# A change to a kernel

A Trainium2 kernel in raw Bass. Each change is traced through the code before it is run; then its result is given, and at the end why.

## The inputs

From the reference program:

~~~python
D_MODEL = 1024
BATCH = 1
SEQ = 512
DEPTH = 2
CHUNK = 64
N_EVEN = (DEPTH + 1) // 2
N_ODD = DEPTH // 2
EPS = 1e-6
POOL_WIDTH = D_MODEL // 2
POOL_WINDOWS = (2, 4, 8, 16)
POOL_N_GROUPS = len(POOL_WINDOWS)
POOL_GROUP = POOL_WIDTH // POOL_N_GROUPS
ATT_HEAD_DIM = 64
ATT_HEADS = (D_MODEL // 2) // ATT_HEAD_DIM
ATT_WIDTH = ATT_HEADS * ATT_HEAD_DIM
ATT_PREV_CHUNKS = 8
REL_CLIP = 256
MIX_IN = POOL_WIDTH + 3 * ATT_WIDTH
MIX_OUT = POOL_WIDTH + ATT_WIDTH
SSM_EXPAND = 2
SSM_D_INNER = SSM_EXPAND * D_MODEL
SSM_HEAD_DIM = 64
SSM_HEADS = SSM_D_INNER // SSM_HEAD_DIM
SSM_GROUPS = 8
SSM_HEADS_PER_GROUP = SSM_HEADS // SSM_GROUPS
SSM_D_STATE = 128
SSM_D_CONV = 4
SSM_CONV_DIM = SSM_D_INNER + 2 * SSM_GROUPS * SSM_D_STATE
SSM_IN = SSM_D_INNER + SSM_CONV_DIM + SSM_HEADS
DT_MIN = 0.001
DT_MAX = 0.1
MOE_GROUPS = 4
MOE_EXPERTS_PER_GROUP = 8
MOE_EXPERTS = MOE_GROUPS * MOE_EXPERTS_PER_GROUP
MOE_TOP_K = 2
MOE_D_FF = D_MODEL // 8
N_EVEN_2 = (DEPTH + 1) // 2
def setup_inputs(seed=0):
    out = dict(first_inputs(seed))
    for name, value in second_inputs(seed + 1).items():
        if name != "x":
            out[name + "_2"] = value
    return out
def setup_inputs(seed=0):
    import zlib
    import numpy as np
    out = dict(_drawn_inputs(seed))
    spreads = {}
    factors = {'pool_scale': 3.438,
     'rel_bias': 4.537,
     'ssm_conv_b': 5.634,
     'ssm_norm_w': 2.728,
     'moe_b_group': 6.864,
     'moe_b_expert': 6.677,
     'ev_q_norm_2': 8.0,
     'ev_k_norm_2': 8.0,
     'ev_v_norm_2': 3.865,
     'od_a_re_2': 64.0,
     'od_log_dt_2': 18.171,
     'od_b_re_2': 29.136,
     'od_b_im_2': 28.168,
     'od_c_re_2': 29.672,
     'od_c_im_2': 29.168,
     'ffn_conv_b_2': 3.437,
     'od_a_im_2': 6.325}
    for name, (base, spread) in spreads.items():
        noise = np.random.default_rng([zlib.crc32(name.encode()), seed]).standard_normal(out[name].shape)
        drawn = base * np.exp(spread * noise) if base else spread * noise
        out[name] = __import__('jax').numpy.asarray(drawn.astype(out[name].dtype))
    for name, factor in factors.items():
        out[name] = (out[name] * factor).astype(out[name].dtype)
    return out
~~~

## The kernel

This version passes the check below. Parts that the changes do not touch are left out, as marked.

~~~python
from contextlib import ExitStack
import concourse.bass as bass
from concourse import mybir
F32 = mybir.dt.float32
F32R = mybir.dt.float32r
I32 = mybir.dt.int32
ACT = mybir.ActivationFunctionType
ALU = mybir.AluOpType
AX = mybir.AxisListType
P = 128
SEQ = 512
D = 1024
KD = D // P
# ... lines 14 to 19 left out
HEADS = 8
HD = 64
REL_CLIP = 256
SSM_G = 8
SSM_H = 32
SSM_INNER = 2048
EXPERTS = 32
GROUPS = 4
# ... lines 28 to 53 left out
        self.unit, self.pair, self.bank = 0, 0, 0
# ... lines 55 to 61 left out
    plan = Plan()
# ... lines 63 to 121 left out
class Engine:
    def __init__(self, eng, chain):
        self.e, self.chain = eng, chain
# ... lines 125 to 127 left out
    def wait(self, sem, events=1):
        entry = self._entry(sem)
        entry[0] += events
        self.e.wait_ge(sem, entry[1] + entry[0])
# ... lines 132 to 136 left out
    def link(self, ins):
        ins.then_inc(self.chain, 1)
        self.wait(self.chain)
# ... lines 140 to 143 left out
        self.engine, self.times, self.per = engine, times, per
# ... lines 145 to 169 left out
    at, n = {}, 0
    for name, _, size in COLUMN_VECTORS:
        at[name] = n
# ... lines 173 to 177 left out
def build(nc, t, out):
    plan = make_plan()
# ... lines 180 to 182 left out
    def sb(name, shape, dt=F32, where=None):
        return (where or ctx).enter_context(nc.sbuf_tensor(name, shape, dt))
# ... lines 185 to 188 left out
    HH = sb("HH", [P, KD, SEQ], F32R)
    r = ExitStack()
    HL = sb("HL", [P, KD, SEQ], F32R, r)
# ... lines 192 to 201 left out
    IDENT = sb("IDENT", [P, P])
    ONES = sb("ONES", [P, P])
# ... lines 204 to 212 left out
    SQ = sb("SQ", [P, 2, SEQ])
    RSTD = sb("RSTD", [P, SEQ])
# ... lines 215 to 218 left out
    DT_W = sb("DT_W", [P, KD, SSM_H], F32, r)
    DT_ROW = sb("DT_ROW", [P, 2, SSM_H], F32, r)
    D_ROW = sb("D_ROW", [P, SSM_H], F32, r)
# ... lines 222 to 228 left out
    FG_W = sb("FG_W", [P, KD, HEADS])
    FG_B = sb("FG_B", [P, HEADS])
# ... lines 231 to 240 left out
    STRIP = sb("STRIP", [P, HEADS, SEQ], F32, r)
    GAP0 = sb("GAP0", [P, 40 * 256 - HEADS * SEQ], F32, r)
# ... lines 243 to 250 left out
    STRIP_ = sb("STRIP_", [P, HEADS, SEQ], F32, r)
# ... lines 252 to 263 left out
    r2 = region()
    BRAW = sb("BRAW", [P, 2, S5_TILES, S5_C], F32, r2)
    BB_PR = sb("BB_PR", [P, 4, S5_TILES, S5_C], F32, r2)
    BB_NEW = sb("BB_NEW", [P, 2, S5_TILES, S5_C], F32, r2)
    r2.close()
    r2 = region()
    TAB = sb("TAB", [P, 2, S5_TILES, S5_IDX], F32, r2)
# ... lines 271 to 273 left out
    TURN_PR = sb("TURN_PR", [P, 4, S5_N], F32, r2)
    TURN_NEW = sb("TURN_NEW", [P, 2, 2, 4, S5_N], F32, r2)
    r2.close()
# ... lines 277 to 279 left out
    r2 = region()
    IN_PLACE = sb("IN_PLACE", [P, 2 * NT, P], F32R, r2)
    IN_SLOT = sb("IN_SLOT", [P, 2 * NT, PAIRS], F32R, r2)
    r2.close()
# ... lines 284 to 292 left out
    GATE = sb("GATE", [P, 12, NT, EPG], F32, r)
    ESEL = sb("ESEL", [P, NT, GROUPS, EPG], F32, r)
    MASK = sb("MASK", [P, 2, NT, EXPERTS], F32, r)
    BOTH = sb("BOTH", [P, NT, EXPERTS], F32, r)
# ... lines 297 to 311 left out
    r.close()
    r = region()
    G = sb("G", [P, 2 * SSM_G, SEQ], F32, r)
# ... lines 315 to 322 stand in the diff
    DECAY = sb("DECAY", [P, 2, TRI], F32, r)
    ACS_ROW = sb("ACS_ROW", [P, 2, SEQ], F32, r)
    DT = sb("DT", [P, NT, SSM_H], F32, r)
# ... lines 326 to 331 stand in the diff
    VA = sb("VA", [P, NT, HALF], F32, r)
    VSQ = sb("VSQ", [P, NT, HALF], F32, r)
    Q1 = sb("Q1", [P, 4, SEQ], F32, r)
    K1 = sb("K1", [P, 4, SEQ], F32, r)
    V1 = sb("V1", [P, NT, HALF], F32, r)
    S1 = sb("S1", [P, 2, TRI], F32, r)
    PT1 = sb("PT1", [P, 2, TRI], F32, r)
    SPAT = sb("SPAT", [P, 4, P], F32, r)
# ... lines 340 to 347 stand in the diff
    MINUS_HEAD = sb("MINUS_HEAD", [P, HEADS, P], F32R, r)
    VR = sb("VR", [P, 16], F32, r)
    AROW = sb("AROW", [S5_TILES, 2, P], F32, r)
# ... lines 351 to 376 left out
    r2 = region()
    CRAW = sb("CRAW", [P, 2, KD, 2, S5_P], F32, r2)
    r2.close()
# ... lines 380 to 394 left out
    PLACE_AT = SQ[:, 1, 0:P]
    OWNER = SQ[:, 0, :].rearrange("p (s e) -> p s e", e=EXPERTS)
    LOGIT_ROW = TMP[:, 0, :]
    SHIFT_W = RSTD[:, 0:KD * (GROUPS + EXPERTS)].rearrange("p (k n) -> p k n", k=KD)
    SHIFT_B = RSTD[:, KD * (GROUPS + EXPERTS):(KD + 1) * (GROUPS + EXPERTS)]
# ... lines 400 to 408 left out
    acs_dram = nc.dram_tensor("acs_scratch", (SSM_H, SEQ), F32, kind="Internal").ap()
# ... lines 410 to 414 left out
    bank_ready = sem("bank_ready")
    bank_free = [sem(f"bank_free{i}") for i in range(4)]
    consts_ready = sem("consts_ready")
# ... lines 418 to 424 left out
    sq_ready, sq_used, var_ready, root_ready = sem("sq_ready"), sem("sq_used"), sem("var_ready"), sem("root_ready")
    pre_ready, hi_ready, h_ready = sem("pre_ready"), sem("hi_ready"), sem("h_ready")
# ... lines 427 to 440 left out
    def mm3(o, wh, wl, xh, xl, start, stop):
        nc.tensor.matmul(o, wh, xh, start=start, stop=False)
        nc.tensor.matmul(o, wh, xl, start=False, stop=False)
        return nc.tensor.matmul(o, wl, xh, start=False, stop=stop)
# ... lines 445 to 451 stand in the diff
            for k in range(tiles):
# ... lines 453 to 458 stand in the diff
        pe.e.wait_ge(split_ready, off + (u + 1))
        for k in range(KD):
            pe.e.wait_ge(h_ready, h + k + 1)
            for m in range(2):
                c = (k * 2 + m) * P
                ins = mm3(pair[:, m, :], WH[:, s, c:c + P], WL[:, s, c:c + P], HH[:, k, :], HL[:, k, :], k == 0, k == KD - 1)
        ins.then_inc(unit_done, 1)
    def last_unit(pe, u, pair):
        s = u % 2
        pe.e.wait_ge(split_ready, u + 1)
        for k in range(KD):
            for m in range(2):
                c = (k * 2 + m) * P
                ins = mm3(pair[:, m, :], WH[:, s, c:c + P], WL[:, s, c:c + P], HH[:, k, :], HL[:, k, :], k == 0, k == KD - 1)
# ... lines 473 to 475 left out
    def unit_tokens(pe, u, pair, ahead_of_last=None):
        s = u % 2
        pe.e.wait_ge(split_ready, u + 1)
        for tt in range(NT):
# ... lines 480 to 482 left out
            for k in range(KD):
                c, a = slice(k * 256, k * 256 + 256), slice(tt * P, tt * P + P)
                ins = mm3(o, HH[:, k, a], HL[:, k, a], WH[:, s, c], WL[:, s, c], k == 0, k == KD - 1)
        ins.then_inc(unit_done, 1)
    def full_pair(eng, u, p, off=0):
        eng.e.wait_ge(unit_done, off + (u + 1))
        return PAIR[p % 2]
    hh = lambda k: HH[:, k, :]
    hl = lambda k: HL[:, k, :]
    def mod(layer, c, k):
        at = (layer * 6 + c) * KD + k
        return MOD[:, at:at + 1]
    def col(name, i):
        at = col_at[name] + i
# ... lines 497 to 507 left out
    def ada_bank(q):
        for name, first, n in (("ada", 0, 1), ("ada_second", 1, 1), ("ada_mixin", 2, 3), ("ada_last", 5, 1), ("ada_norm1", 9, 3)):
            if first <= q < first + n:
                return plan.b[name] + q - first
    def dve_ada(dve, first, last):
        for n in range(first, last):
# ... lines 514 to 526 left out
    def pe_ada(pe, q, o=None):
# ... lines 528 to 531 left out
        for m in range(KD):
            ins = nc.tensor.matmul(o[:, m:m + 1], ada_sum(q)[:, m * P:m * P + P], ONES[:, 0:1], start=True, stop=True)
# ... lines 534 to 541 left out
        at = col_at["ada_b"] + q * KD
# ... lines 543 to 552 left out
    def load_unit(sp, first, second, off=0, u=None):
# ... lines 554 to 557 left out
        if u >= 2 or not isinstance(off, int):
            sp.wait_ge(split_ready, off + (u - 1))
# ... lines 560 to 669 left out
        pool, link = engine.e, engine.link
# ... lines 671 to 698 left out
    def split_unit(pool, u, off=0):
        s = u % 2
        pool.wait_ge(landed[s], off * 16 + landed_count(u))
        if u >= 2 or not isinstance(off, int):
            pool.wait_ge(unit_done, off + (u - 1))
        pool.tensor_tensor(TURN[:, s:s + 1], ONES[:, 0:1], ONES[:, 0:1], ALU.mult)
        pool.tensor_scalar(WH[:, s], RAW[:, s], 1.0, 1.0, ALU.mult, ALU.mult).then_inc(split_hi, 1)
        pool.wait_ge(split_hi, off + (u + 1))
# ... lines 707 to 710 left out
    def split_units(pool, first, last):
        last = min(last, plan.unit)
# ... lines 713 to 763 left out
    FINAL, PLAIN = 4, 8
# ... lines 765 to 768 left out
    def pe_norm(pe, n):
        bank = take_bank(pe, plan.b[f"norm{n}"])
        for k in range(KD):
            pe.wait(sq_ready)
# ... lines 773 to 798 left out
    def pe_norm_final(pe):
        both, one = (take_bank(pe, plan.b[f"norm{FINAL}"] + i) for i in range(2))
        for k in range(KD):
            pe.wait(sq_ready)
# ... lines 803 to 815 left out
    def act_norm_final(act):
        pairs = residual_pairs(FINAL)
        act.e.activation(MX[:, 0, 0, 0:1], ONES[:, 0:1], ACT.Sqrt)
        for k in range(KD):
# ... lines 820 to 824 left out
            act.e.activation(square_buffer(FINAL, k), X[:, k, :], ACT.Square).then_inc(sq_ready, 1)
# ... lines 826 to 830 left out
    def act_high(act, n):
        b = factor_bank(n)
        for k in range(KD):
# ... lines 834 to 837 left out
            act.e.activation(HH[:, k, :], norm_buffer(k), ACT.Copy).then_inc(norm_hi, 1)
    def act_square(act, k):
        if k >= 2:
            act.wait(part_used)
        act.e.activation(SQ[:, k % 2, :], X[:, k, :], ACT.Square).then_inc(part_ready, 1)
        if k == KD - 1:
            act.passed(part_used, 1)
    def dve_sum(dve, k, parts):
        dve.wait(part_ready)
        if k == 1:
            dve.e.tensor_tensor(RSTD[:], parts[:, 0, :], parts[:, 1, :], ALU.add).then_inc(part_used, 2)
        elif k > 1:
            dve.wait(part_used, 2 if k == 2 else 1)
            dve.e.tensor_tensor(RSTD[:], RSTD[:], parts[:, k % 2, :], ALU.add).then_inc(part_used if k < KD - 1 else total_ready, 1)
    def pe_total(pe, n):
        bank = take_bank(pe, plan.b[f"norm{n}"])
        pe.wait(total_ready)
        nc.tensor.matmul(bank[:], ONES[:], RSTD[:], start=True, stop=True).then_inc(bank_ready, 1)
# ... lines 856 to 864 left out
    def dve_cut(dve, n, k):
# ... lines 866 to 871 left out
        ins.then_inc(h_ready, 1)
# ... lines 873 to 876 left out
        at = col_at["final"], col_at["norm_mix"]
# ... lines 878 to 880 left out
    def dve_norm_final(dve):
        b = plan.b[f"norm{FINAL}"]
        both, one = RSTD[:, 0:P], RSTD[:, P:2 * P]
# ... lines 884 to 887 left out
        dve.e.scalar_tensor_tensor(both, one, EPS, both, ALU.mult, ALU.add).then_inc(var_ready, 1)
        dve.wait(root_ready)
        dve.e.reciprocal(both, both).then_inc(bank_free[b % 4], 1)
# ... lines 891 to 894 left out
        for k in range(KD):
            if k >= 4:
                dve.wait(h_ready)
# ... lines 898 to 905 left out
    def act_root(act, tile, ready):
        act.wait(ready)
        act.e.activation(tile, tile, ACT.Sqrt).then_inc(root_ready, 1)
    def residual_pairs(n):
        last = plan.p[f"norm{n}"]
# ... lines 911 to 915 left out
    def act_norm(act, n):
# ... lines 917 to 922 left out
        for k in range(KD):
# ... lines 924 to 928 left out
            act.e.activation(square_buffer(n, k), X[:, k, :], ACT.Square).then_inc(sq_ready, 1)
# ... lines 930 to 934 left out
    def pool_norm(pool):
        for k in range(KD):
            pool.wait(norm_hi)
            pool.e.tensor_tensor(HL[:, k, :], norm_buffer(k), HH[:, k, :].bitcast(F32), ALU.subtract).then_inc(h_ready, 1)
    def dve_rstd(dve, total, tile, count):
        ins = dve.e.tensor_scalar(tile, total, 1.0 / count, EPS, ALU.mult, ALU.add)
        ins.then_inc(var_ready, 1)
        dve.wait(root_ready)
        dve.link(dve.e.reciprocal(tile, tile))
    def dve_root(dve, n, columns=SEQ):
        b = plan.b[f"norm{n}"]
        bank, tile = full_bank(dve, b), RSTD[:, 0:columns]
        dve.e.tensor_scalar(tile, bank[:, 0:columns], 1.0 / D, EPS, ALU.mult, ALU.add).then_inc(var_ready, 1)
        dve.wait(root_ready)
        dve.e.reciprocal(tile, tile).then_inc(bank_free[b % 4], 1)
        dve.e.wait_ge(bank_free[b % 4], b // 4 + 1)
    def dve_norm(dve, n):
# ... lines 952 to 955 left out
        if n == PLAIN:
            for k in range(KD):
                ins = dve.e.scalar_tensor_tensor(HF[:, k, :], X[:, k, :], gain(k), factor[:], ALU.mult, ALU.mult)
                if k == 0:
                    ins.then_inc(h_ready, 1)
# ... lines 961 to 963 left out
        def scale(k):
            if k >= 4:
                dve.wait(h_ready)
            dve.e.tensor_tensor(norm_buffer(k), X[:, k, :], factor[:], ALU.mult)\
                 .then_inc(dve.chain if k < KD - 1 else bank_free[b % 4], 1)
        scale(0)
        for k in range(KD):
            if k + 1 < KD:
                scale(k + 1)
            if k < KD - 1:
                dve.wait(dve.chain)
# ... lines 975 to 979 left out
    def dve_residual(dve, name, n, units_per_pair, gate, first=0):
# ... lines 981 to 991 left out
    def pe_matrix(pe, name, n, first=0):
# ... lines 993 to 1005 left out
    def act_copy_pairs(act, name, first, n, to, tokens, func=ACT.Copy, scale=1.0):
# ... lines 1007 to 1073 left out
    def dve_pool_low(dve):
        for g in range(4):
            dve.wait(hi_ready)
            dve.e.tensor_tensor(HL[:, g, :], norm_buffer(g), HH[:, g, :].bitcast(F32), ALU.subtract).then_inc(half_ready, 1)
    def act_pool(act):
        for g in range(4):
            b = plan.b["pool"] + g
            act.e.wait_ge(bank_free[b % 4], b // 4 + 1)
            act.e.activation(HH[:, g, :], norm_buffer(g), ACT.Copy).then_inc(hi_ready, 1)
# ... lines 1083 to 1147 left out
    def dve_attention(dve, n, s, bias):
# ... lines 1149 to 1168 left out
        def rest(i):
            dve.wait(hi_ready)
            dve.e.tensor_tensor(HL[:, 4 + i, :], out_half(n, i), HH[:, 4 + i, :].bitcast(F32),
# ... lines 1172 to 1182 left out
        for h in range(HEADS):
# ... lines 1184 to 1188 left out
            if h + 2 < HEADS:
# ... lines 1190 to 1194 left out
        rest(HEADS // 2 - 1)
    def act_attention(act, n, s, pt):
# ... lines 1197 to 1203 left out
        def high(i):
            act.wait(w["out"], 2)
            act.e.activation(HH[:, 4 + i, :], out_half(n, i), ACT.Copy).then_inc(hi_ready, 1)
# ... lines 1207 to 1221 left out
        for h in range(HEADS):
            copy(h)
            if h + 2 < HEADS:
# ... lines 1225 to 1227 left out
        high(HEADS // 2 - 1)
# ... lines 1229 to 1240 left out
    PAIR_BUFFER = [PAIR_W0[:], PAIR_W[:, 0], PAIR_W[:, 1]]
    narrow_ready = sem("narrow_ready")
    steps_of = lambda c: (PAIRS + 1 - c) // 2
# ... lines 1244 to 1265 stand in the diff
        dve.link(dve.e.tensor_tensor(scratch, values, bcast(best, 2, n), ALU.is_equal))
        dve.link(dve.e.tensor_tensor(scratch, scratch, bcast(FALLING[:, EPG - n:EPG], 1, NT), ALU.mult))
        first = GATE[:, 11, :, 0]
        dve.link(dve.e.tensor_reduce(first, scratch, AX.X, ALU.max))
        dve.link(dve.e.tensor_tensor(mark, scratch, bcast(first, 2, n), ALU.is_equal))
    def dve_router(dve, layer):
# ... lines 1272 to 1276 left out
        dve.wait(root_ready)
# ... lines 1278 to 1291 left out
        group, e1, e2, scratch = GATE[:, 0, :, 0:GROUPS], GATE[:, 1], GATE[:, 2], GATE[:, 3]
# ... lines 1293 to 1296 left out
        dve_first_max(dve, gl, gmax, group, scratch[:, :, 0:GROUPS], GROUPS)
        dve.e.tensor_tensor(expo[:, :, 0:GROUPS], gl, bcast(gmax, 2, GROUPS), ALU.subtract)
        dve.link(dve.e.tensor_tensor(ESEL[:], LOGIT[:, :, GROUPS:].rearrange("p t (g e) -> p t g e", e=EPG),
                                     bcast(group, 3, EPG), ALU.mult))
# ... lines 1301 to 1305 left out
        for r, e in enumerate((e1, e2)):
            ins = dve.e.tensor_tensor(MASK[:, r].rearrange("p t (g e) -> p t g e", e=EPG), bcast(e, 2, GROUPS),
                                      bcast(group, 3, EPG), ALU.mult)
# ... lines 1309 to 1313 left out
        bank = full_bank(dve, b)
# ... lines 1315 to 1324 left out
        dve.link(dve.e.tensor_tensor_scan(end, ONES[:, 0:1].broadcast_to([P, EXPERTS]), n, 0.0, ALU.mult, ALU.add))
# ... lines 1326 to 1357 left out
        dve.e.tensor_copy(SLOT_E[:, 0:1], ONES[:, 0:1]).then_inc(w["index"], 1)
# ... lines 1359 to 1368 left out
    def pe_shift(pe, layer):
        b = plan.b[f"shift{layer}"]
        pe.wait(moe_sems["shift"])
        nc.tensor.matmul(take_bank(pe, b)[:, 0:GROUPS + EXPERTS], ONES[:], SHIFT_B, start=True, stop=True).then_inc(bank_ready, 1)
# ... lines 1373 to 1375 left out
        at = (6 * layer + 3) * KD
# ... lines 1377 to 1392 left out
    def pe_router_logits(pe, layer):
        b, n = plan.b[f"moe{layer}"], GROUPS + EXPERTS
        pe.wait(narrow_ready)
        bank = take_bank(pe, b)
        for k in range(KD):
            pe.wait(h_ready)
# ... lines 1399 to 1401 left out
        bank = take_bank(pe, b + 1)
        for tt in range(NT):
# ... lines 1404 to 1406 left out
        bank = take_bank(pe, b + 2)
        for tt in range(NT):
# ... lines 1409 to 1422 left out
    def pe_router(pe, layer):
# ... lines 1424 to 1435 left out
        bank = take_bank(pe, b + 2)
        both = BOTH[:].rearrange("p t e -> p (t e)")
        nc.tensor.matmul(bank[:, 0:NT * EXPERTS], STRICT[:], both, start=True, stop=True)
        nc.tensor.matmul(bank[:, NT * EXPERTS:2 * NT * EXPERTS], ONES[:], both, start=True, stop=True).then_inc(bank_ready, 1)
        by_token(2)
        by_token(3)
        bank = take_bank(pe, b + 3)
# ... lines 1443 to 1453 left out
    def act_router(act, layer):
# ... lines 1455 to 1457 left out
        act.e.activation(TOKEN_RSTD, TOKEN_RSTD, ACT.Sqrt).then_inc(root_ready, 1)
# ... lines 1459 to 1461 left out
        for tt in range(NT):
# ... lines 1463 to 1469 left out
    def pe_moe(pe, layer):
# ... lines 1471 to 1494 left out
        def turn(s):
# ... lines 1496 to 1498 left out
            nc.tensor.transpose(bank[:, 0:P], HID[:, s % 2, :], IDENT[:]).then_inc(bank_ready, 2)
# ... lines 1500 to 1530 left out
        pair = take_pair(pe, rows_pair(layer, PAIRS))
        for tt in range(NT):
# ... lines 1533 to 1567 left out
        for tt in range(NT):
# ... lines 1569 to 1572 left out
        for tt in range(NT):
# ... lines 1574 to 1578 left out
        for at in (0, 32, 64, 96):
# ... lines 1580 to 1608 left out
        for tt in range(NT):
# ... lines 1610 to 1677 left out
    def sp_moe(engine, layer):
# ... lines 1679 to 1699 left out
            matrix(i, 1)
            sp.wait_ge(w["down"], before)
            matrix(i, 2)
# ... lines 1703 to 1709 stand in the diff
        return slice(n, n + size) if isinstance(expr, int) else bass.ds(expr + n, size)
    def settle(act):
        act.e.wait_ge(consts_ready, 1)
# ... lines 1713 to 1729 left out
    def pe_dt_rows(pe):
        pe.wait(ssm_sems["log_ready"])
        bank = take_bank(pe, plan.b["dt"] + 2)
        for tt in range(NT):
            ins = nc.tensor.transpose(bank[0:SSM_H, tt * P:tt * P + P], DTS[:, 4, tt, :], IDENT[:])
        ins.then_inc(bank_ready, 1)
    def pe_dt_columns(pe):
        pe.wait(ssm_sems["cum_ready"])
        bank = take_bank(pe, plan.b["dt"] + 3)
        for tt in range(NT):
            ins = nc.tensor.transpose(bank[:, tt * SSM_H:tt * SSM_H + SSM_H], ACS[:, 1, tt * P:tt * P + P],
                                      IDENT[0:SSM_H, 0:SSM_H])
        ins.then_inc(bank_ready, 1)
    def act_dt_exp(act):
        w = ssm_sems
# ... lines 1745 to 1747 left out
    def act_dt_rows(act):
        w = ssm_sems
# ... lines 1750 to 1752 left out
        for hh in range(2):
            act_decay_row(act, 0, hh)
# ... lines 1755 to 1760 left out
    def dve_dt_logits(dve):
        w, b = ssm_sems, plan.b["dt"]
        logits = dve_logits(dve, b, SSM_H)
# ... lines 1764 to 1769 left out
    def dve_dt_sums(dve):
        w, b = ssm_sems, plan.b["dt"] + 2
        dve.e.tensor_copy(ACS[:, 0, :], full_bank(dve, b)[0:SSM_H, :]).then_inc(bank_free[b % 4], 1)
        dve.e.wait_ge(bank_free[b % 4], b // 4 + 1)
        dve.e.tensor_tensor_scan(ACS[:, 1, :], ONES[0:SSM_H, 0:1].broadcast_to([SSM_H, SEQ]), ACS[:, 0, :], 0.0,
                                 ALU.mult, ALU.add).then_inc(w["cum_ready"], 1)
    def dve_dt_columns(dve):
# ... lines 1777 to 1785 stand in the diff
    def conv_tiles(c, j):
        return (2, (16 + c, 24 + c), 2) if j == 0 else (0, (2 * c, 2 * c + 1), 4)
    def act_ssm_conv(act, e, c, j):
        w, par = ssm_sems, c % 2
        first, tiles, step = conv_tiles(c, j)
        p = plan.p["ssm"] + 3 * c + j
        pair = full_pair(act, plan.u["ssm"] + 3 * c + j, p, times(e, 6))
        settle(act)
        for m, ct in enumerate(tiles):
            wc = COLS[:, at(times(e, step), col_at["conv_w"] + 3 * 32 + ct)]
            bc = COLS[:, at(times(e, step), col_at["conv_b"] + ct)]
            act.e.activation(CONV[:, par, first + m, :], pair[:, m, :], ACT.Identity, bias=bc, scale=wc).then_inc(w["conv_in"], 1)
        act.e.wait_ge(evac[p % 2], turns(e, 3) + (p // 2 + 1))
        both = CONV[:, par, first:first + 2, :]
        act.e.activation(both, both, ACT.Silu).then_inc(w["conv_ready"], 1)
    def act_ssm_gate(act, e, c):
        u, p = plan.u["ssm"] + 3 * c + 2, plan.p["ssm"] + 3 * c + 2
        pair = full_pair(act, u, p, times(e, 6))
        act.e.activation(ZS[:, c % 2], pair[:], ACT.Silu).then_inc(evac[p % 2], 1)
    def dve_ssm_conv(dve, e, c, j):
        w, par = ssm_sems, c % 2
        first, tiles, step = conv_tiles(c, j)
        p = plan.p["ssm"] + 3 * c + j
        pair = PAIR[p % 2]
        for m, ct in enumerate(tiles):
            acc = CONV[:, par, first + m, :]
            dve.wait(w["conv_in"])
            for sh in range(1, 4):
                wc = COLS[:, at(times(e, step), col_at["conv_w"] + (3 - sh) * 32 + ct)]
# ... lines 1815 to 1818 left out
    def ssm_scores_bank(c, j):
        return plan.b["ssm"] + (8 * c - 1 if c else 0) + j
    def ssm_norm_bank(c):
        return plan.b["ssm"] + (8 * c + 12 if c + 1 < SSM_G else 8 * SSM_G - 1)
    def ssm_heads_bank(c, m):
        return plan.b["ssm"] + 8 * c + 5 + m
    CB_HOME = {0: (2, 0), 1: (3, 0), 3: (3, 384), 2: (4, 0)}
    def pe_ssm_scores(pe, e, c):
        par = c % 2
        pe.wait(ssm_sems["conv_ready"], 2)
        for m in range(2):
            bank = take_bank(pe, ssm_scores_bank(c, m), turns(e, 4))
            for tt in range(NT):
                ins = nc.tensor.transpose(bank[:, tt * P:tt * P + P], CONV[:, par, m, tt * P:tt * P + P], IDENT[:])
# ... lines 1833 to 1840 left out
    def pe_ssm_heads(pe, e, c, m):
        w = ssm_sems
        bank = take_bank(pe, ssm_heads_bank(c, m), turns(e, 4))
        pe.wait(w["masked"], 2)
        for i in range(NT):
            for hd in (2 * m, 2 * m + 1):
                a = (hd % 2) * HD
                ins = nc.tensor.matmul(bank[a:a + HD, i * P:SEQ], XDT[:, i, hd * HD:hd * HD + HD],
                                       DECAY[:, hd % 2, TRI_AT[i]:TRI_AT[i] + SEQ - i * P], start=i == 0, stop=i == NT - 1)
                if hd == 0 and i == NT - 1:
# ... lines 1851 to 1861 stand in the diff
            act.wait(w["decay_in"])
            act.e.activation(DECAY[:, hd % 2, :], DECAY[:, hd % 2, :], ACT.Exp).then_inc(w["decay_out"], 1)
            if more or hd < 2:
                act_decay_row(act, 0 if e is None else e * 8, 4 * c + hd + 2)
    def act_ssm_square(act, e, c):
        w = ssm_sems
        act.wait(w["gated"])
        settle(act)
        act.e.activation(SQ[:], G[:, at(times(e, 4), 2 * c, 2), :], ACT.Square).then_inc(sq_ready, 1)
    def dve_ssm_scores(dve, e, c):
        for m in range(2):
            b = ssm_scores_bank(c, m)
            bank = full_bank(dve, b, turns(e, 4))
            dt = DT[:, :, at(times(e, 8), 4 * c + 2 * m, 2)]
            dve.e.tensor_tensor(XDT[:, :, m * P:m * P + P].rearrange("p t (h q) -> p t h q", q=HD),
# ... lines 1877 to 1885 left out
    def dve_ssm_decay(dve, e, c, heads):
        w = ssm_sems
        for hd in heads:
            if hd == 2:
                dve.wait(w["first_head"])
# ... lines 1891 to 1893 left out
            for i in range(NT):
                cum = ACS_COL[:, i, at(times(e, 8), 4 * c + hd)]
                ins = dve.e.tensor_scalar(DECAY[:, hd % 2, TRI_AT[i]:TRI_AT[i] + SEQ - i * P], ACS_ROW[:, hd % 2, i * P:SEQ],
                                          cum, 0.0, ALU.subtract, ALU.min)
            ins.then_inc(w["decay_in"], 1)
    def dve_ssm_mask(dve, heads):
        w = ssm_sems
        for hd in heads:
            dve.wait(w["decay_out"])
            dve.e.tensor_tensor(DECAY[:, hd % 2, :], DECAY[:, hd % 2, :], CBM[:], ALU.mult).then_inc(w["masked"], 1)
    def dve_ssm_output(dve, e, c):
        w, par = ssm_sems, c % 2
        for m in range(2):
            b = ssm_heads_bank(c, m)
            bank = full_bank(dve, b, turns(e, 4))
            dve.e.scalar_tensor_tensor(TMP[:, m, :], CONV[:, par, m, :], D_COL[:, at(times(e, 4), 2 * c + m)], bank[:],
# ... lines 1910 to 1915 stand in the diff
    def dve_ssm_root(dve, e, c):
        b = ssm_norm_bank(c)
        dve.wait(root_ready)
        dve.e.reciprocal(RSTD[:], RSTD[:]).then_inc(bank_free[b % 4], 1)
    def dve_ssm_norm(dve, e, c):
        b = ssm_norm_bank(c)
        dve.e.wait_ge(bank_free[b % 4], turns(e, 4) + (b // 4 + 1))
        for m in range(2):
            gm = G[:, at(times(e, 4), 2 * c + m), :]
            ins = dve.e.scalar_tensor_tensor(gm, gm, COLS[:, at(times(e, 4), col_at["ssm_norm"] + 2 * c + m)],
                                             bcast(RSTD[:], 1, 1), ALU.mult, ALU.mult)
        dve.link(ins)
    def ssm_program(eng, group, per):
        group(None, 0)
        with eng.loop((SSM_G - 2) // 2, per) as i:
            for c in (1, 2):
                group(i, c)
        group(None, SSM_G - 1)
    def pe_ssm(pe):
        w = ssm_sems
        def unit(e, c, j):
            if c < SSM_G:
                pe_ssm_unit(pe, e, c, j)
            else:
                pe_ssm_out_unit(pe, 0, j)
        def group(e, c):
# ... lines 1942 to 1944 left out
            unit(e, c + 1, 0)
            pe_ssm_heads(pe, e, c, 0)
            unit(e, c + 1, 1)
            pe_ssm_heads(pe, e, c, 1)
# ... lines 1949 to 1960 stand in the diff
        w = ssm_sems
        def conv(e, c, j):
            if c < SSM_G:
                act_ssm_conv(act, e, c, j)
        def group(e, c):
# ... lines 1966 to 1968 left out
            if c:
                act_root(act, RSTD[:], var_ready)
# ... lines 1971 to 1981 left out
        ssm_program(act, group, {w["decay_in"]: 8, w["gated"]: 2, var_ready: 2})
        act_root(act, RSTD[:], var_ready)
    def dve_ssm(dve):
        w = ssm_sems
        def conv(e, c, j):
            if c < SSM_G:
# ... lines 1988 to 1993 stand in the diff
            dve_ssm_decay(dve, e, c, (0, 1))
            if c:
                dve_ssm_variance(dve, e, c - 1)
# ... lines 1997 to 2001 left out
            if last:
# ... lines 2003 to 2007 left out
            if last:
# ... lines 2009 to 2011 left out
        dve_dt_logits(dve)
        dve_dt_sums(dve)
# ... lines 2014 to 2020 stand in the diff
        dve_ssm_norm(dve, None, SSM_G - 1)
    def act_ssm_out(act, half):
        if half == 0:
            act.e.wait_ge(unit_done, plan.u["ssmout"])
        for k in range(KD):
# ... lines 2026 to 2032 left out
            act.e.activation(HH[:, k, :], G[:, half * KD + k, :], ACT.Copy).then_inc(hi_ready, 1)
    g_ready = sem("g_ready")
    def dve_ssm_out(dve):
        dve.e.tensor_copy(RSTD[:, 0:1], ONES[:, 0:1]).then_inc(g_ready, 1)
# ... lines 2037 to 2041 left out
        for k in range(KD):
# ... lines 2043 to 2045 left out
            dve_sum(dve, k, SQ)
    def dve_ssm_out_low(dve, half):
        for k in range(KD):
            dve.wait(hi_ready)
            dve.e.tensor_tensor(HL[:, k, :], G[:, half * KD + k, :], HH[:, k, :].bitcast(F32), ALU.subtract)\
                 .then_inc(h_ready, 1)
        dve.passed(h_ready, KD)
    def dve_ssm_out_pair(dve, half, i):
        p = plan.p["ssmout"] + 4 * half + i
        pair = full_pair(dve, plan.u["ssmout"] + 4 * half + i, p)
# ... lines 2056 to 2059 left out
    def pe_ssm_out_unit(pe, half, i):
        u, pair = plan.u["ssmout"] + 4 * half + i, take_pair(pe, plan.p["ssmout"] + 4 * half + i)
        if i == 0:
            first_unit(pe, u, pair, pe.seen(h_ready))
            pe.passed(h_ready, KD)
        elif i == 3:
            last_unit(pe, u, pair)
        else:
            unit_channels(pe, u, pair, hh, hl, KD)
# ... lines 2069 to 2074 left out
    QK_RSTD = (RSTD, PT1[:, 0, SEQ:2 * SEQ])
    def evin_copied(eng, first):
        for p in (plan.p["evin"] + first, plan.p["evin"] + first + 1):
            eng.e.wait_ge(evac[p % 2], p // 2 + 1)
    def pe_evin(pe):
        b = plan.b["gate"]
        for i in range(10):
            u, pair = plan.u["evin"] + i, take_pair(pe, plan.p["evin"] + i)
            if i == 0:
                first_unit(pe, u, pair, pe.seen(h_ready))
                pe.passed(h_ready, KD)
# ... lines 2086 to 2094 stand in the diff
                for g in range(4):
                    ins = nc.tensor.transpose(bank[:, g * P:g * P + P], SPAT[:, g, :], IDENT[:])
                ins.then_inc(bank_ready, 1)
            if i == 3:
                pe.wait(gate_sems["log_ready"])
                bank = take_bank(pe, b + 3)
                for tt in range(NT):
                    ins = nc.tensor.transpose(bank[0:HEADS, tt * P:tt * P + P], FGL[:, 5, tt, :], IDENT[:])
# ... lines 2103 to 2110 left out
    def pe_qk_sums(pe, i):
        bank = take_bank(pe, plan.b[("qsums", "ksums")[i]])
        for m in range(4):
            pe.wait(sq_ready)
# ... lines 2115 to 2122 left out
    def act_evin(act):
# ... lines 2124 to 2139 left out
        act_squares(act, 1)
        act_copy_pairs(act, "evin", 8, 1, V1, True)
        act_qk_root(act, 1)
# ... lines 2143 to 2149 stand in the diff
        dve.e.tensor_tensor(FGL[:, 5], logits, bcast(FG_B[:], 1, NT), ALU.add).then_inc(bank_free[b % 4], 1)
        dve.e.wait_ge(bank_free[b % 4], b // 4 + 1)
        dve.link(dve.e.tensor_scalar(QK_GAIN[:, 0:1], QK_GAIN[:, 0:1], HD ** -0.5, None, ALU.mult))
# ... lines 2153 to 2161 left out
        dve.e.tensor_copy(total, full_bank(dve, b)[0:HEADS, :]).then_inc(bank_free[b % 4], 1)
        dve.e.wait_ge(bank_free[b % 4], b // 4 + 1)
        dve.link(dve.e.tensor_tensor_scan(total, ONES[0:HEADS, 0:1].broadcast_to([HEADS, SEQ]), total, 0.0, ALU.mult, ALU.add))
        dve.e.tensor_copy(FCUT[HD:HD + HEADS], total)
        dve.link(dve.e.tensor_copy(FCUT[0:HEADS], total))
        for at in (32, HD + 32):
            ins = dve.e.tensor_tensor(FCUT[at:at + HEADS], total, FCUT[0:HEADS].bitcast(F32), ALU.subtract)
# ... lines 2169 to 2189 left out
    def act_gmlp(act):
        for g in range(4):
            act.wait(pre_ready)
            act.e.activation(HH[:, g, :], VSQ[:, g, :], ACT.Copy).then_inc(hi_ready, 1)
# ... lines 2194 to 2212 left out
    def dve_gmlp_low(dve):
        for g in range(4):
            dve.wait(hi_ready)
            dve.e.tensor_tensor(HL[:, g, :], VSQ[:, g, :], HH[:, g, :].bitcast(F32), ALU.subtract).then_inc(half_ready, 1)
    def act_squares(act, i):
        for m in range(4):
            act.e.activation(norm_buffer(m), (Q1, K1)[i][:, m, :], ACT.Square).then_inc(sq_ready, 1)
    def act_qk_root(act, i):
        b = plan.b[("qsums", "ksums")[i]]
        act.e.wait_ge(bank_free[b % 4], b // 4 + 1)
        act.e.activation(QK_RSTD[i][:], QK_RSTD[i][:], ACT.Sqrt).then_inc(root_ready, 1)
    def dve_heads(dve):
# ... lines 2225 to 2228 left out
        for m in range(4):
            ins = dve.e.tensor_copy(HEAD_SPREAD[32 * m:32 * m + 2, :].rearrange("p (h c) -> p h c", c=HD), bcast(IDENT[0:2, 0:2], 2, HD))
        dve.link(ins)
    def dve_qk_inverse(dve, i):
        b = plan.b[("qsums", "ksums")[i]]
        dve.e.tensor_scalar(QK_RSTD[i][:], full_bank(dve, b)[:], 1.0 / HD, EPS, ALU.mult, ALU.add).then_inc(bank_free[b % 4], 1)
        dve.wait(root_ready)
# ... lines 2236 to 2244 left out
    def pe_ffn(pe, layer):
# ... lines 2246 to 2253 left out
        with pe.e.Fori(0, 2) as i:
            for c in range(2):
                pair = take_pair(pe, p0 + FB + c, i)
                for j, (k0, n) in enumerate(FFN_PARTS):
                    if c == 0:
                        pe.e.wait_ge(w["hidden_ready"], FB * layer + k0 + n)
                    unit_channels(pe, u0 + FB + 3 * c + j, pair, lambda k: FHH[:, k0 + k, :], lambda k: FHL[:, k0 + k, :], n,
                                  first=j == 0, last=j == 2, off=i * 6)
    def act_ffn(act, layer):
        w, p0 = ffn_sems, plan.p[f"ffn{layer}"]
        def convolve(e, u):
# ... lines 2265 to 2267 left out
            for m in range(2):
                wc = COLS[:, at(times(e, 2), col_at["fconv_w"] + layer * 6 * FB + 4 * FB + m * FB + u)]
                bc = COLS[:, at(times(e, 2), col_at["fconv_b"] + layer * 2 * FB + m * FB + u)]
                act.e.activation((SQ, FUP)[m][:, u % 2, :], PAIR[p % 2][:, m, :], ACT.Identity, bias=bc, scale=wc).then_inc(w["conv_in"], 1)
            act.e.wait_ge(evac[p % 2], turns(e, 1) + (p // 2 + 1))
            act.e.activation(SQ[:, u % 2, :], SQ[:, u % 2, :], ACT.Silu).then_inc(w["gate"], 1)
        def high(e, u):
            act.wait(w["hidden"])
            settle(act)
            act.e.activation(FHH[:, at(times(e, 2), u), :], TMP[:, u % 2:u % 2 + 1, :], ACT.Copy).then_inc(w["hidden_hi"], 1)
# ... lines 2278 to 2294 left out
    def dve_ffn(dve, layer):
        w, u0, p0 = ffn_sems, plan.u[f"ffn{layer}"], plan.p[f"ffn{layer}"]
        def scale(e, u):
            pair = full_pair(dve, u0 + u, p0 + u, times(e, 2))
            dve.e.tensor_tensor(pair[:], pair[:], bcast(RSTD[:], 1, 2), ALU.mult).then_inc(w["scaled"], 1)
        def convolve(e, u):
# ... lines 2301 to 2311 left out
            dve.e.tensor_tensor(TMP[:, u % 2, :], SQ[:, u % 2, :], FUP[:, u % 2, :], ALU.mult).then_inc(w["hidden"], 1)
# ... lines 2313 to 2380 left out
    def act_ple_squares(act):
        p0 = plan.p["ple0"] + 4
        act.e.activation(MX[:, 0, 0, 0:1], ONES[:, 0:1], ACT.Sqrt)
        for k in range(KD):
# ... lines 2385 to 2387 left out
            act.e.activation(SQ[:, k % 2, :], X[:, k, :], ACT.Square).then_inc(sq_ready, 1)
# ... lines 2389 to 2395 left out
    def dve_ple(dve, layer):
        u0, p0 = plan.u[f"ple{layer}"], plan.p[f"ple{layer}"]
        for i in range(4):
            p = p0 + i
            pair = full_pair(dve, u0 + i, p)
            dve.e.tensor_tensor(PGATE[:, 2 * i:2 * i + 2, :], pair[:], bcast(RSTD[:], 1, 2), ALU.mult).then_inc(evac[p % 2], 1)
# ... lines 2402 to 2482 left out
        bank = take_bank(pe, b)
# ... lines 2484 to 2513 left out
        bank = full_bank(dve, b)
# ... lines 2515 to 2522 left out
        tt, ts, stt, nearest = s5_steps(dve)
# ... lines 2524 to 2539 left out
        tt, ts, stt, nearest = s5_steps(dve)
# ... lines 2541 to 2548 left out
        tt, ts, stt, nearest = s5_steps(dve)
# ... lines 2550 to 2563 left out
        tt, ts, stt, nearest = s5_steps(dve)
# ... lines 2565 to 2595 left out
        tt, ts, stt, nearest = s5_steps(dve)
# ... lines 2597 to 2608 left out
        tt, ts, stt, nearest = s5_steps(dve)
# ... lines 2610 to 2653 left out
    def dve_s5_turning(dve, k):
        w, par, tiles = s5_sems, k % 2, slice(4 * k, 4 * k + 4)
# ... lines 2656 to 2671 left out
    def pool_s5_inputs(pool, k):
        w, par, tiles = s5_sems, k % 2, slice(4 * k, 4 * k + 4)
# ... lines 2674 to 2685 left out
    def pool_s5_outputs(pool, k):
        w, par, tiles = s5_sems, k % 2, slice(4 * k, 4 * k + 4)
# ... lines 2688 to 2714 left out
        bank = take_bank(pe, s5_a(k, "u"))
# ... lines 2716 to 2728 left out
    def pe_s5_prepare(pe, k):
# ... lines 2730 to 2732 left out
        if k == 0:
            pe.wait(h_ready)
# ... lines 2735 to 2740 left out
        pair = take_pair(pe, plan.p["s5"] + k)
# ... lines 2742 to 2750 left out
        bank = take_bank(pe, s5_a(k, "kernel"))
# ... lines 2752 to 2762 left out
        bank = take_bank(pe, s5_y(k), t2(e, 3))
# ... lines 2764 to 2769 left out
        bank = take_bank(pe, s5_out(k), t2(e, 3))
# ... lines 2771 to 2845 left out
    def act_s5_gelu(act, e, k):
        w, par, b = s5_sems, k % 2, s5_out(k)
        act.e.activation(SQ[:, par, :], full_bank(act, b)[:], ACT.Gelu_apprx_tanh).then_inc(bank_free[b % 4], 1)
        act.e.wait_ge(bank_free[b % 4], b // 4 + 1)
        settle(act)
        act.e.activation(HH[:, step_at(e, k), :], SQ[:, par:par + 1, :], ACT.Copy).then_inc(hi_ready, 1)
# ... lines 2852 to 2964 left out
        pair = PAIR[p % 2]
# ... lines 2966 to 2990 left out
    def dve_s5_rest(dve, e, k):
        par = k % 2
        dve.wait(hi_ready)
        dve.e.tensor_tensor(HL[:, step_at(e, k), :], SQ[:, par:par + 1, :], HH[:, step_at(e, k), :].bitcast(F32), ALU.subtract)\
             .then_inc(h_ready, 1)
# ... lines 2996 to 3018 left out
    def pe_store(pe):
        b = plan.b["store"]
        for k in range(KD):
            read_pair(pe, plan.p["ple1"] + 4 + k // 2)
            bank = take_bank(pe, b + k)
            for tt in range(NT):
                ins = nc.tensor.transpose(bank[:, tt * P:tt * P + P], X[:, k, tt * P:tt * P + P], IDENT[:])
# ... lines 3026 to 3072 left out
    def pe_program(pe):
# ... lines 3074 to 3090 left out
        pe_norm_factor(pe, 2, plan.p["ssm"])
# ... lines 3092 to 3110 left out
    def dve_program(dve):
# ... lines 3112 to 3116 left out
        dve_strip(dve)
        dve.wait(strip_ready)
        dve_attention(dve, 0, S0, lambda h: STRIP[:, h, :])
# ... lines 3120 to 3126 stand in the diff
        dve_ssm_out(dve)
        dve_router(dve, 1)
        dve_moe(dve, 1)
# ... lines 3130 to 3145 left out
    def pool_program(pool):
# ... lines 3147 to 3168 left out
        split_units(pool.e, plan.u["glu"] + 2, plan.unit)
# ... lines 3170 to 3222 left out
~~~

## The check

Each version is built for the chip and then run in the instruction-level simulator with its race detector on. The run must end, and the outputs must be finite and agree with the reference within bounds. A version can fail by a data race, a semaphore race, a deadlock, NaN or inf, wrong values, a read of memory that it has not written, or a refusal by the build. The simulator fills memory that was never written with NaN and refuses most reads of bytes that still belong to an earlier tile.

## Change 1, to the kernel above

~~~diff
--- before.py
+++ after.py
@@ -315,8 +315,7 @@
     ZS = sb("ZS", [P, 2, 2, SEQ], F32, r)
     CONV = sb("CONV", [P, 2, 4, SEQ], F32, r)
     r2 = region()
-    DT_WH = sb("DT_WH", [P, KD, SSM_H], F32R, r2)
-    DT_WL = sb("DT_WL", [P, KD, SSM_H], F32R, r2)
+    DT_CUT = sb("DT_CUT", [P, KD, 2, SSM_H], F32R, r2)
     r2.close()
     XDT = sb("XDT", [P, NT, 256], F32, r)
     CBM = sb("CBM", [P, TRI], F32, r)
@@ -326,6 +325,7 @@
     DTS = sb("DTS", [P, 6, NT, SSM_H], F32, r)
     ACS = sb("ACS", [SSM_H, 2, SEQ], F32, r)
     ACS_COL = sb("ACS_COL", [P, NT, SSM_H], F32, r)
+    DT_STACK = sb("DT_STACK", [2 * SSM_H, SSM_H], F32, r)
     r.close()
     r = region()
     UA = sb("UA", [P, 4, SEQ], F32, r)
@@ -340,8 +340,8 @@
     SPAT_T = sb("SPAT_T", [P, 4, P], F32, r)
     SPAT_B = sb("SPAT_B", [P, 4, P], F32, r)
     V_GAIN = sb("V_GAIN", [P, HALF], F32, r)
-    FG_WH = sb("FG_WH", [P, KD, HEADS], F32R, r)
-    FG_WL = sb("FG_WL", [P, KD, HEADS], F32R, r)
+    FG_CUT = sb("FG_CUT", [P, KD, 2, HEADS], F32R, r)
+    FG_STACK = sb("FG_STACK", [2 * HEADS, HEADS], F32, r)
     FGL = sb("FGL", [P, 6, NT, HEADS], F32, r)
     FCUM = sb("FCUM", [HEADS, SEQ], F32, r)
     FCUT = sb("FCUT", [P, SEQ], F32R, r)
@@ -445,7 +445,7 @@
     def pe_hold_clock(pe, o, n):
         for _ in range(n):
             nc.tensor.matmul(o.rearrange("p (t n) -> p t n", n=P), IDENT[:], bcast(ONES[:], 1, NT), start=True, stop=True)
-    def unit_channels(pe, u, pair, xh, xl, tiles, first=True, last=True, off=0):
+    def unit_channels(pe, u, pair, xh, xl, tiles, first=True, last=True, off=0, between=None):
         s = u % 2
         pe.e.wait_ge(split_ready, off + (u + 1))
         for m in range(2):
@@ -453,6 +453,8 @@
                 c = (k * 2 + m) * P
                 ins = mm3(pair[:, m, :], WH[:, s, c:c + P], WL[:, s, c:c + P], xh(k), xl(k),
                           first and k == 0, last and k == tiles - 1)
+            if between and m == 0:
+                between()
         ins.then_inc(unit_done, 1)
     def first_unit(pe, u, pair, h, off=0):
         s = u % 2
@@ -1244,22 +1246,27 @@
     def dve_cut_narrow(dve, wh, wl, w):
         dve.link(dve.e.tensor_copy(wh, w))
         dve.e.tensor_tensor(wl, w, wh.bitcast(F32), ALU.subtract).then_inc(narrow_ready, 1)
-    def pe_logits(pe, b, wh, wl, n, fresh):
+    def pe_logits(pe, b, cut, n):
         pe.wait(narrow_ready)
         bank = take_bank(pe, b)
         for k in range(KD):
-            if fresh:
-                pe.wait(h_ready)
-            ins = mm3(bank[0:n, :], wh[:, k, :], wl[:, k, :], HH[:, k, :], HL[:, k, :], k == 0, k == KD - 1)
+            both = cut[:, k].rearrange("p a n -> p (a n)")
+            nc.tensor.matmul(bank[0:2 * n, :], both, HH[:, k, :], start=k == 0, stop=False)
+            ins = nc.tensor.matmul(bank[0:2 * n, :], both, HL[:, k, :], start=False, stop=k == KD - 1)
         ins.then_inc(bank_ready, 1)
+    def pe_logits_sum(pe, b, stack, n):
         pe.e.wait_ge(bank_free[b % 4], b // 4 + 1)
         bank = take_bank(pe, b + 1)
         for tt in range(NT):
-            ins = nc.tensor.transpose(bank[:, tt * n:tt * n + n], RSTD[0:n, tt * P:tt * P + P], IDENT[0:n, 0:n])
+            ins = nc.tensor.matmul(bank[:, tt * n:tt * n + n], RSTD[0:2 * n, tt * P:tt * P + P], stack, start=True, stop=True)
         ins.then_inc(bank_ready, 1)
+    def dve_cut_pair(dve, cut, stack, w, n):
+        dve.link(dve.e.tensor_copy(stack, IDENT[0:2 * n, 0:n]))
+        dve.e.tensor_tensor(stack, stack, IDENT[0:2 * n, n:2 * n], ALU.add)
+        dve_cut_narrow(dve, cut[:, :, 0], cut[:, :, 1], w)
     def dve_logits(dve, b, n):
         bank = full_bank(dve, b)
-        dve.e.tensor_copy(RSTD[0:n, :], bank[0:n, :]).then_inc(bank_free[b % 4], 1)
+        dve.e.tensor_copy(RSTD[0:2 * n, :], bank[0:2 * n, :]).then_inc(bank_free[b % 4], 1)
         return full_bank(dve, b + 1)[:, 0:NT * n].rearrange("p (t n) -> p t n", n=n)
     def dve_first_max(dve, values, best, mark, scratch, n):
         dve.link(dve.e.tensor_reduce(best, values, AX.X, ALU.max))
@@ -1703,7 +1710,7 @@
         last = max(i for i in range(BASE_PAIRS) if i % 3 == 1)
         sp.wait_ge(w["up"], PAIRS * layer + STEP_OF[last] + 1)
     ssm_sems = {s: sem(f"ssm_{s}") for s in ("exp_in", "exp_out", "log_ready", "cum_ready", "cum_saved", "conv_in", "conv_ready",
-                                             "decay_in", "decay_out", "masked", "first_head", "gated")}
+                                             "decay_in", "decay_out", "masked", "first_head", "gated", "squared")}
     row_landed = [sem("decay_row_landed0"), sem("decay_row_landed1")]
     SERIES = [1 / 13, 1 / 11, 1 / 9, 1 / 7, 1 / 5, 1 / 3]
     def at(expr, n, size=1):
@@ -1777,9 +1784,9 @@
         b = plan.b["dt"] + 3
         dve.link(dve.e.tensor_copy(ACS_COL[:].rearrange("p t h -> p (t h)"), full_bank(dve, b)[:, 0:NT * SSM_H]))
         dve.e.tensor_copy(RSTD[0:1, 0:1], ONES[0:1, 0:1]).then_inc(bank_free[b % 4], 1)
-    def pe_ssm_unit(pe, e, c, j):
+    def pe_ssm_unit(pe, e, c, j, between=None):
         pair = take_pair(pe, plan.p["ssm"] + 3 * c + j, turns(e, 3))
-        unit_channels(pe, plan.u["ssm"] + 3 * c + j, pair, hh, hl, KD, off=times(e, 6))
+        unit_channels(pe, plan.u["ssm"] + 3 * c + j, pair, hh, hl, KD, off=times(e, 6), between=between)
     def turns(e, n):
         return 0 if e is None else e * n
     times = turns
@@ -1851,11 +1858,9 @@
                     ins.then_inc(w["first_head"], 1)
         ins.then_inc(bank_ready, 1)
     def pe_ssm_norm(pe, e, c):
-        pe.wait(sq_ready)
+        pe.wait(ssm_sems["squared"])
         bank = take_bank(pe, ssm_norm_bank(c), turns(e, 4))
-        for m in range(2):
-            ins = nc.tensor.matmul(bank[:], ONES[:], SQ[:, m, :], start=m == 0, stop=m == 1)
-        ins.then_inc(bank_ready, 1)
+        nc.tensor.matmul(bank[:], ONES[:], SQ[:, 0, :], start=True, stop=True).then_inc(bank_ready, 1)
     def act_ssm_decay(act, e, c, heads, more):
         w = ssm_sems
         for hd in heads:
@@ -1910,6 +1915,9 @@
                                        ALU.mult, ALU.add).then_inc(bank_free[b % 4], 1)
         dve.e.wait_ge(bank_free[b % 4], turns(e, 4) + (b // 4 + 1))
         dve.e.tensor_tensor(G[:, at(times(e, 4), 2 * c, 2), :], TMP[:], ZS[:, par], ALU.mult).then_inc(w["gated"], 1)
+    def dve_ssm_square(dve):
+        dve.wait(sq_ready)
+        dve.e.tensor_tensor(SQ[:, 0, :], SQ[:, 0, :], SQ[:, 1, :], ALU.add).then_inc(ssm_sems["squared"], 1)
     def dve_ssm_variance(dve, e, c):
         bank = full_bank(dve, ssm_norm_bank(c), turns(e, 4))
         dve.e.tensor_scalar(RSTD[:], bank[:], 1.0 / 256, EPS, ALU.mult, ALU.add).then_inc(var_ready, 1)
@@ -1949,12 +1957,13 @@
             unit(e, c + 1, 2)
         first_unit(pe, plan.u["ssm"], take_pair(pe, plan.p["ssm"]), pe.seen(h_ready))
         pe.passed(h_ready, KD)
-        pe_logits(pe, plan.b["dt"], DT_WH, DT_WL, SSM_H, False)
-        unit(None, 0, 1)
+        b = plan.b["dt"]
+        pe_logits(pe, b, DT_CUT, SSM_H)
+        pe_ssm_unit(pe, None, 0, 1, lambda: pe_logits_sum(pe, b, DT_STACK[:], SSM_H))
         pe_dt_rows(pe)
         unit(None, 0, 2)
         pe_dt_columns(pe)
-        ssm_program(pe, group, {w["conv_ready"]: 4, w["masked"]: 8, sq_ready: 2})
+        ssm_program(pe, group, {w["conv_ready"]: 4, w["masked"]: 8, w["squared"]: 2})
         pe_ssm_norm(pe, None, SSM_G - 1)
         pe_ssm_out_unit(pe, 0, 3)
     def act_ssm(act):
@@ -1988,6 +1997,8 @@
                 dve_ssm_conv(dve, e, c, j)
         def group(e, c):
             last = c == SSM_G - 1
+            if c:
+                dve_ssm_square(dve)
             dve_ssm_scores(dve, e, c)
             if last:
                 dve_ssm_out_low(dve, 0)
@@ -2014,7 +2025,8 @@
         conv(None, 0, 1)
         dve_dt_columns(dve)
         ssm_program(dve, group, {w["conv_in"]: 8, w["first_head"]: 2, w["decay_out"]: 8, row_landed[0]: 64, row_landed[1]: 64,
-                                 root_ready: 2, dve.chain: 22})
+                                 root_ready: 2, sq_ready: 2, dve.chain: 22})
+        dve_ssm_square(dve)
         dve_ssm_variance(dve, None, SSM_G - 1)
         dve_ssm_out_pair(dve, 0, 2)
         dve_ssm_root(dve, None, SSM_G - 1)
@@ -2086,9 +2098,9 @@
             elif i in (2, 3, 8, 9):
                 unit_tokens(pe, u, pair, (lambda: pe_qk_spread(pe, 1)) if i == 9 else None)
             else:
-                unit_channels(pe, u, pair, hh, hl, KD)
+                unit_channels(pe, u, pair, hh, hl, KD, between=(lambda: pe_logits_sum(pe, b, FG_STACK[:], HEADS)) if i == 1 else None)
             if i == 0:
-                pe_logits(pe, b, FG_WH, FG_WL, HEADS, False)
+                pe_logits(pe, b, FG_CUT, HEADS)
             if i == 1:
                 pe.e.wait_ge(gmlp_landed, 48)
                 bank = take_bank(pe, b + 2)
@@ -2143,7 +2155,7 @@
         act_copy_pairs(act, "evin", 9, 1, V1[:, :, 256:], True)
     def dve_evin(dve):
         w, b = gate_sems, plan.b["gate"]
-        dve_cut_narrow(dve, FG_WH[:], FG_WL[:], FG_W[:])
+        dve_cut_pair(dve, FG_CUT, FG_STACK[:], FG_W[:], HEADS)
         dve_heads(dve)
         logits = dve_logits(dve, b, HEADS)
         b += 1
@@ -3120,7 +3132,7 @@
         dve_mixout(dve)
         dve_router(dve, 0)
         dve_moe(dve, 0)
-        dve_cut_narrow(dve, DT_WH[:], DT_WL[:], DT_W[:])
+        dve_cut_pair(dve, DT_CUT, DT_STACK[:], DT_W[:], SSM_H)
         dve_norm(dve, 2)
         dve_dt_start(dve)
         dve_ssm(dve)
~~~

### Trace

1. The hunks, in order.
   - `DT_WH`/`DT_WL` become `DT_CUT` [P, 8, 2, 32].
   - `DT_STACK` [64, 32] is appended to the SSM region.
   - `FG_WH`/`FG_WL` become `FG_CUT`, and `FG_STACK` [16, 8] is added.
   - `unit_channels` gains a `between` callback.
   - `pe_logits` stacks both weight halves into 2n output rows. `pe_logits_sum` replaces the transposes by matmuls against the stack. `dve_cut_pair` builds the stack, and `dve_logits` copies 2n rows.
   - A semaphore `squared` is added, and `pe_ssm_unit` forwards `between`.
   - `pe_ssm_norm` waits on `squared` and runs one matmul.
   - `dve_ssm_square` waits on `sq_ready` and adds the halves of `SQ`.
   - The PE and DVE loop tables, `pe_evin`, `dve_evin` and `dve_program` are adapted.

2. Space. `DT_WH` plus `DT_WL` took 2·8·32·4 = 2048 B per partition, and `DT_CUT` takes 8·2·32·4 = 2048 B in the same subregion. `XDT` and what follows keep their offsets. `DT_STACK` adds 128 B, and `FG_STACK` adds 32 B ahead of `FGL`. Growth is small. Which earlier buffers lie under those bytes depends on omitted allocations and stays open.

3. Is the stack the right matrix? For n = 32, `IDENT[0:64, 0:32]` is one on rows 0–31, and `IDENT[0:64, 32:64]` is one on rows 32–63. Their sum is two identities stacked. The linked copy orders the in-place add after the copy. The two inputs of the add both start at partition 0. The add precedes the linked copy in `dve_cut_narrow` on the same strict-FIFO engine, and the subtract after it raises `narrow_ready`. PE starts at `pe.wait(narrow_ready)`. For n = 8 the same holds with 16 rows.

4. Are the new matmuls legal and equal in value? `both` is a contiguous [128, 64] F32R slice. Its output is `bank[0:64, :]`, 512 fp32 columns, one bank. The group starts at k = 0 with `HH` and stops at k = 7 with `HL`. Rows 0–31 hold wh·(hh+hl) and rows 32–63 hold wl·(hh+hl). The later product `RSTD[0:64, 128 tokens]`.T @ stack sums the two into [128, 32] per token tile. This gains the small wl·hl term and loses nothing.

5. Can `between` deadlock or disturb an open group? It runs after m = 0 is complete, before m = 1 starts. `pe_logits_sum` waits `bank_free[b % 4]` for the DVE copy, which depends on bank b, whose increment was issued by PE in the preceding unit. In `pe_evin` the callback takes b+1 at i = 1, and the code after that unit takes b+2, so bank order is kept. The target banks are not the pair that the unit accumulates in. `RSTD` is complete when its copy raises `bank_free`.

6. Now the `sq_ready` handover. The removed `pe.wait(sq_ready)` in `pe_ssm_norm` ordered PE's reads of `SQ` after ACT's `act.e.activation(SQ[:], G[...], ACT.Square).then_inc(sq_ready, 1)`. DVE now does `dve.wait(sq_ready)` before reading `SQ`. What value does that wait carry?

7. `Engine.wait` does `entry[0] += events` and then `self.e.wait_ge(sem, entry[1] + entry[0])`. The count belongs to the engine object: it grows by that engine's own waits, and skipped events are added by calls such as `act.passed(part_used, 1)`, `pe.passed(h_ready, KD)` and `dve.passed(h_ready, KD)`. So a consumer that joins an old semaphore must first account for earlier increments.

8. How far has `sq_ready` advanced before SSM? `act_squares` raises it once per m in range(4) for Q1 and again for K1, which is 8 increments in the first attention part. `act_norm` raises it once per k, 8 per norm. Those waits are PE's: `pe_norm` and `pe_qk_sums` each say `pe.wait(sq_ready)`. Every printed wait on `sq_ready` before this change is PE's. The body of `_entry` is left out, but the printed `passed` calls only make sense if counts start without foreign events.

9. Does the diff bring DVE's count up? It adds `dve.wait(sq_ready)` and the table entry `sq_ready: 2`, and no `dve.passed(sq_ready, ...)`. The table entry can only account for increments inside the loop, two groups per trip. So the first wait, in group c = 1, asks for about 1, while the semaphore is already at 8 or more. In the second group it asks for 2, and at the last, after eight groups, for 8. All of these are met long before.

10. What else might order the first DVE read? At the end of group 0, `dve_ssm_output` raises `gated`. ACT waits on `gated` and then squares 1024 columns into `SQ`. DVE's next group begins with `dve_ssm_square`, whose wait is already met, so `tensor_tensor(SQ[:, 0, :], SQ[:, 0, :], SQ[:, 1, :])` reads and writes `SQ[:, 0]` while ACT writes it. The only other chain, `gated` from DVE to ACT, points the wrong way. The engines run independently, as the Trainium skill's overview says, with only semaphores between them. Nothing orders the pair.

11. PE's side has the mirrored gap. It no longer counts the 8 SSM squares, and no `pe.passed(sq_ready, 8)` is added. A later `pe_norm` or `pe_norm_final` therefore waits for values 8 too low and reads squares early.

12. Reuse after the read: ACT's next square needs `gated` of the next group. DVE raises that only after `dve_ssm_variance` has seen PE's bank for the earlier group, so PE's read of `SQ[:, 0]` is closed. `squared` starts at zero, with DVE as its only producer and PE as its only consumer, so its counts 1 to 8 match.

13. Weighing: the logits part traces clean, apart from unseen aliases of the two stacks. The first fault is the unsynchronised ACT write and DVE read and write of `SQ` in SSM group 1, present on every schedule because the wait is stale. Wrong variances would follow, but the race detector should speak first. The remaining doubt is the omitted `_entry`. The forecast is a data race.

Verdict before the run: it fails with a data race (chance of passing: 8 in 100).

### Result

The version failed with a data race.

~~~text
RaceCondition: Single-core race (core 0)
WRITE(SQ) without proper synchronization with prior op READ(SQ) which is DVE instruction #551, but this WRITE is only synchronized with DVE instructions through #550.
Prior Instruction I-14101 : DVE TensorTensor wait:S[sq_ready]>=R[DVE_tmp_14098] out=[dt.float32@SQ_set:[[1024, 128], [1, 512]]] in=[dt.float32@SQ_set:[[1024, 128], [1, 512]], dt.float32@SQ_set+512:[[1024, 128], [1, 512]]] op=AluOpType.add  update:S[ssm_squared]++1
Current Instruction I-568 : ACT Activation wait:S[consts_ready]>=1 out=[dt.float32@SQ_set:[[1024, 128], [1, 1024]]] in=[dt.float32@G_set:[[8192, 128], [1, 1024]], 0, 1, 0] func=ActivationFunctionType.Square  update:S[sq_ready]++1
~~~

## Trying a fix

Steps 9 and 10 found it: I-14101 is the loop's first `dve_ssm_square`, I-568 group 0's square into `SQ` (`G` offset 0), unordered after #550. A fresh semaphore gives DVE a count without history and also spares PE the eight uncounted `sq_ready` increments.

~~~diff
--- before.py
+++ after.py
@@ -1711,5 +1711,5 @@
         sp.wait_ge(w["up"], PAIRS * layer + STEP_OF[last] + 1)
     ssm_sems = {s: sem(f"ssm_{s}") for s in ("exp_in", "exp_out", "log_ready", "cum_ready", "cum_saved", "conv_in", "conv_ready",
-                                             "decay_in", "decay_out", "masked", "first_head", "gated", "squared")}
+                                             "decay_in", "decay_out", "masked", "first_head", "gated", "squares", "squared")}
     row_landed = [sem("decay_row_landed0"), sem("decay_row_landed1")]
     SERIES = [1 / 13, 1 / 11, 1 / 9, 1 / 7, 1 / 5, 1 / 3]
@@ -1873,5 +1873,5 @@
         act.wait(w["gated"])
         settle(act)
-        act.e.activation(SQ[:], G[:, at(times(e, 4), 2 * c, 2), :], ACT.Square).then_inc(sq_ready, 1)
+        act.e.activation(SQ[:], G[:, at(times(e, 4), 2 * c, 2), :], ACT.Square).then_inc(w["squares"], 1)
     def dve_ssm_scores(dve, e, c):
         for m in range(2):
@@ -1917,5 +1917,5 @@
         dve.e.tensor_tensor(G[:, at(times(e, 4), 2 * c, 2), :], TMP[:], ZS[:, par], ALU.mult).then_inc(w["gated"], 1)
     def dve_ssm_square(dve):
-        dve.wait(sq_ready)
+        dve.wait(ssm_sems["squares"])
         dve.e.tensor_tensor(SQ[:, 0, :], SQ[:, 0, :], SQ[:, 1, :], ALU.add).then_inc(ssm_sems["squared"], 1)
     def dve_ssm_variance(dve, e, c):
@@ -2026,5 +2026,5 @@
         dve_dt_columns(dve)
         ssm_program(dve, group, {w["conv_in"]: 8, w["first_head"]: 2, w["decay_out"]: 8, row_landed[0]: 64, row_landed[1]: 64,
-                                 root_ready: 2, sq_ready: 2, dve.chain: 22})
+                                 root_ready: 2, w["squares"]: 2, dve.chain: 22})
         dve_ssm_square(dve)
         dve_ssm_variance(dve, None, SSM_G - 1)
~~~

`squares` starts at zero: ACT raises it once per group, and DVE waits for 1 before the loop's first sum, two per trip and 8 after the last group. PE's `sq_ready` counts again match the remaining increments. The next ACT square follows the sum through `gated`. Risks are the semaphore total, an omitted consumer that counts SSM's `sq_ready` increments, and a later fault that the race hid; the logits part ran earlier without a report, so a pass is likely. Chance of passing: 83 in 100.

The patched version passed the check.

The run confirms that the data race is gone and that no later fault shows in the check; the patched version was not run on a chip. It does not test the four lines apart, nor PE's later `sq_ready` counts on their own. The patch cures the fault: each sum follows its own square, and the stacked logits and the single norm matmul stay. It costs one more semaphore. Not all of the logits part ran before the race: only the SSM half does, while the half in `pe_evin` uses buffers of the region after SSM's, so the failing run says nothing of that half and the passing run had to show it. That no omitted consumer counts SSM's old increments was likely, and the pass agrees.

## Why change 1 failed

By `Engine.wait`, a count belongs to the engine that waits; an engine that takes over a used semaphore must first count the earlier increments. Before the change, PE's `pe.wait(sq_ready)` carried a count that included them, and PE alone read the squares. A chip would be harmed: by the Trainium skill's overview, engines synchronise only through semaphores, so DVE could sum stale or half-written squares.

The trace in hindsight. One statement in step 8 is false: the 8 increments of `act_squares` do not come before SSM. They square `Q1` and `K1`, whose buffers are allocated in the region after the SSM region, and they stand in `act_evin`, beside the query and key norms of the second model. The conclusion stands, because a norm that runs through `act_norm` raises `sq_ready` 8 times; that norm 2 does so before SSM is likely, since its ACT call is left out. Steps 7, 9 and 10 decided it. The message settles the doubt over the omitted `_entry`, since the wait on `sq_ready` did not order the add. Step 11's second fault, PE counting 8 too low afterwards, follows from the code but was not reached by the failing run; the patched version lacks it, because SSM squares no longer raise `sq_ready`. Step 2's aliasing and part of step 12's group order rested on left-out lines; the pass of the patched version raised no objection there.

To carry over. When a change moves the consumer of a reused, monotonically counted semaphore to another engine, check that the new engine's count includes every increment that can land before the one it needs, and that the old engine, where it waits on that semaphore again, still counts the ones it no longer awaits. A loop-table entry covers only the increments inside the loop.
